# A change to a kernel

A Trainium2 kernel in raw Bass. Each change is traced through the code before it is run; then its result is given, and at the end why.

## The inputs

From the reference program:

~~~python
D_MODEL = 1024
BATCH = 1
SEQ = 512
DEPTH = 2
HEAD_DIM = 64
D_MIX = D_MODEL
DIFF_WIDTH = D_MIX // 2
DIFF_HEADS = DIFF_WIDTH // (2 * HEAD_DIM)
SWA_WIDTH = D_MIX - DIFF_WIDTH
SWA_HEADS = SWA_WIDTH // HEAD_DIM
SWA_KV_HEADS = 2
SWA_GROUP = SWA_HEADS // SWA_KV_HEADS
WINDOW = 128
BLOCK = 128
ROPE_THETA = 10000.0
D_FF = -(-8 * D_MODEL // (3 * 256)) * 256
EPS = 1e-6
NEG = -1e30
DQ_DIFF = DIFF_HEADS * 2 * HEAD_DIM
DK_DIFF = DIFF_HEADS * 2 * HEAD_DIM
DV_DIFF = DIFF_HEADS * 2 * HEAD_DIM
DQ_SWA = SWA_HEADS * HEAD_DIM
DK_SWA = SWA_KV_HEADS * HEAD_DIM
DV_SWA = SWA_KV_HEADS * HEAD_DIM
SPLITS = tuple(np.cumsum([DQ_DIFF, DK_DIFF, DV_DIFF, DQ_SWA, DK_SWA])[:].tolist())
D_IN_PROJ = DQ_DIFF + DK_DIFF + DV_DIFF + DQ_SWA + DK_SWA + DV_SWA
kernel_name = "hymba_diffattn_swa_sink_sandwich_adaln"
_drawn_inputs = setup_inputs
def setup_inputs(seed: int = 0) -> dict:
    key = jax.random.key(seed)
    ks = jax.random.split(key, 20)
    f32 = jnp.float32
    nrm = lambda k, shape, s: jax.random.normal(k, shape, f32) * s
    gain = lambda k, shape: 1.0 + 0.02 * jax.random.normal(k, shape, f32)
    return {
        "x": nrm(ks[0], (BATCH, SEQ, D_MODEL), 1.0),
        "c": nrm(ks[1], (BATCH, D_MODEL), 1.0),
        "ada_w": nrm(ks[2], (DEPTH, D_MODEL, 6 * D_MODEL), 0.5 * D_MODEL ** -0.5),
        "ada_b": nrm(ks[3], (DEPTH, 6 * D_MODEL), 0.02),
        "g_mix_pre": gain(ks[4], (DEPTH, D_MODEL)),
        "g_mix_post": gain(ks[5], (DEPTH, D_MODEL)),
        "g_ffn_pre": gain(ks[6], (DEPTH, D_MODEL)),
        "g_ffn_post": gain(ks[7], (DEPTH, D_MODEL)),
        "w_in": nrm(ks[8], (DEPTH, D_MODEL, D_IN_PROJ), D_MODEL ** -0.5),
        "lambda_q1": nrm(ks[9], (DEPTH, HEAD_DIM), 0.1),
        "lambda_k1": nrm(ks[10], (DEPTH, HEAD_DIM), 0.1),
        "lambda_q2": nrm(ks[11], (DEPTH, HEAD_DIM), 0.1),
        "lambda_k2": nrm(ks[12], (DEPTH, HEAD_DIM), 0.1),
        "subln_g": gain(ks[13], (DEPTH, 2 * HEAD_DIM)),
        "sinks": nrm(ks[14], (DEPTH, SWA_HEADS), 0.5),
        "w_out": nrm(ks[15], (DEPTH, D_MIX, D_MODEL), D_MIX ** -0.5),
        "w_gate": nrm(ks[16], (DEPTH, D_MODEL, D_FF), D_MODEL ** -0.5),
        "w_up": nrm(ks[17], (DEPTH, D_MODEL, D_FF), D_MODEL ** -0.5),
        "w_down": nrm(ks[18], (DEPTH, D_FF, D_MODEL), D_FF ** -0.5),
    }
def setup_inputs(seed=0):
    import zlib
    import numpy as np
    out = dict(_drawn_inputs(seed))
    spreads = {}
    factors = {'g_mix_pre': 6.206,
     'g_mix_post': 5.997,
     'g_ffn_pre': 5.162,
     'g_ffn_post': 6.918,
     'lambda_q1': 8.0,
     'lambda_k1': 3.756,
     'lambda_q2': 3.335,
     'lambda_k2': 2.902,
     'subln_g': 6.787,
     'sinks': 8.0}
    for name, (base, spread) in spreads.items():
        noise = np.random.default_rng([zlib.crc32(name.encode()), seed]).standard_normal(out[name].shape)
        drawn = base * np.exp(spread * noise) if base else spread * noise
        out[name] = __import__('jax').numpy.asarray(drawn.astype(out[name].dtype))
    for name, factor in factors.items():
        out[name] = (out[name] * factor).astype(out[name].dtype)
    return out
~~~

## The kernel

This version passes the check below. Parts that the changes do not touch are left out, as marked.

~~~python
from contextlib import ExitStack
import math
import concourse.bass as bass
from concourse import mybir
F32 = mybir.dt.float32
F32R = mybir.dt.float32r
BF16 = mybir.dt.bfloat16
ALU = mybir.AluOpType
ACT = mybir.ActivationFunctionType
AX_X = mybir.AxisListType.X
P = 128
NEG = -1e30
EPS = 1e-6
HEAD = 64
PAIRS = 11
U_FFN = 13
U_DOWN = U_FFN + 2 * PAIRS
UNITS = U_DOWN + PAIRS
def mixer_steps():
    steps = [("swa", i, j) for i in range(4) for j in range(4)]
    for group in range(2):
        steps += [("diff", i, 2 * group + h) for i in range(4) for h in range(2)]
    return steps
STEPS = mixer_steps()
N_STEPS = len(STEPS)
N_DIFF = sum(kind == "diff" for kind, _, _ in STEPS)
N_SWA = N_STEPS - N_DIFF
def products(unit, tile):
    return [("group", unit, tile), ("group_end", unit, tile)]
# ... lines 30 to 37 stand in the diff
            tl.append(("turn_x", n - 2, 0))
        if n < 4:
            tl += products(second, n)
        if pre and n >= 2:
            tl.append(("h", n - 2, 0))
        if pre and 1 <= n <= 4:
            tl.append(("square_x", n - 1, 0))
        if n < 4:
            tl.append(("square_y", n, 0))
        if pre and 1 <= n <= 4:
            tl.append(("norm", n - 1, 0))
        if n < 4:
            tl.append(("update", n, 0))
        tl += behind.get(n, [])
    return tl
def split(unit):
    return [("split", unit, 0), ("split", unit, 1)]
FIRST_UNITS = (products(1, 0) + products(0, 2) + [("turn_qk", 0, 0), ("evac", 0, 2)] + products(1, 1) + products(1, 2)
               + [("turn_qk", 0, 1)])
# ... lines 57 to 88 stand in the diff
            out.append(("scores", n, 0))
        if is_step(n - 1, ("diff",)):
# ... lines 91 to 98 stand in the diff
        if is_step(n - 2):
            kind, i, h = STEPS[n - 2]
            out.append(("values", n - 2, 0))
# ... lines 102 to 105 left out
        for m in (n - 3, n - 4):
            late = m in late_turn
            if is_step(m) and (m == n - 4) == late and (STEPS[m][0], STEPS[m][2]) in (("swa", 3), ("diff", 3)):
# ... lines 109 to 128 stand in the diff
    for u, t in [(2, 3)] + [(u, t) for u in range(3, 9) for t in range(4)]:
        end = back(n, LATE)
        chunk = {2: 1, 4: 2, 8: 4}.get(u)
        before = {3: 1, 5: 2}.get(u)
# ... lines 133 to 142 left out
    for t in range(4):
        middle = front(n) + back(n, LATE)
        end = front(n + 1) + back(n + 1, LATE)
# ... lines 146 to 157 left out
def hymba_kernel(nc, x, c, ada_w, ada_b, g_mix_pre, g_mix_post, g_ffn_pre, g_ffn_post, w_in,
                 lambda_q1, lambda_k1, lambda_q2, lambda_k2, subln_g, sinks, w_out,
                 w_gate, w_up, w_down, rope, out):
    _, SEQ, D = x.shape
    DEPTH = w_in.shape[0]
    F = w_gate.shape[2]
    T = SEQ // P
    K = D // P
    FB = F // P
# ... lines 167 to 169 left out
    UNIT = 2048
    assert T == 4 and K == 8 and SH == 8 and UNITS % 2 == 0 and FB == 2 * PAIRS
    LAM_INIT = [0.8 - 0.6 * math.exp(-0.3 * layer) for layer in range(DEPTH)]
# ... lines 173 to 179 stand in the diff
        return ([(*item, 0) for item in (into_mixer() if layer else prologue()) + MIXER[layer]]
                + [(*item, 1) for item in into_ffn(layer == 0)])
    with ExitStack() as ctx:
        def sb(name, shape, dt=F32):
            return ctx.enter_context(nc.sbuf_tensor(name, shape, dt))
        def sem(name):
            return ctx.enter_context(nc.semaphore(name))
# ... lines 187 to 189 left out
        wide = sb("wide", [P, FB * SEQ])
# ... lines 191 to 197 left out
        ada_acc = sb("ada_acc", [P, 1024])
# ... lines 199 to 208 left out
        ones = sb("ones", [P, P])
        c_sb = sb("c_sb", [P, 3, K])
# ... lines 211 to 235 left out
        first_bias = scr[:, :, :].rearrange("p s n -> p (s n)")
        ps = ctx.enter_context(nc.psum_tensor("ps", [P, 8, 512], F32))
        BS, BT, BO = 4, 6, 7
# ... lines 239 to 242 left out
        ada_in = [sem(f"ada_in{s}") for s in range(5)]
        first_bias_in = sem("first_bias_in")
        ada_block_in = sem("ada_block_in")
        gg_in = [sem(f"gg_in{s}") for s in range(2)]
        consts = sem("consts")
# ... lines 248 to 253 stand in the diff
        lo_done = sem("lo_done")
        unit_done = sem("unit_done")
# ... lines 256 to 268 left out
        turned = sem("turned")
        turn_free = sem("turn_free")
# ... lines 271 to 282 left out
        ada_done = sem("ada_done")
        late_summed = sem("late_summed")
        late_mod_ready = sem("late_mod_ready")
        gate_ready = sem("gate_ready")
        up_ready = sem("up_ready")
# ... lines 288 to 293 left out
        turn_use = {"gains": 1}
        for layer in range(DEPTH):
            for kind, a, b, _ in timeline(layer):
                if kind in ("turn_qk", "turn_o", "probs"):
                    turn_use[layer, kind, a, b] = len(turn_use) + 1
# ... lines 299 to 310 stand in the diff
        CHUNK_OF = {0: 0, 2: 1, 4: 2, 6: 3, 8: 4}
        BARE = (1, 3, 5, 7, 9, 10, 11)
        def wait_unit_end(eng, layer, u):
# ... lines 314 to 323 left out
            elif u < U_DOWN:
                done = FB * layer + 2 * ((u - U_FFN) // 2) + 2
# ... lines 326 to 339 left out
        def step_keys(n):
            kind, i, _ = STEPS[n]
            return (min(i, 1) + 1) * P if kind == "swa" else (i + 1) * P
        def rows(w, k0, k1):
# ... lines 344 to 364 left out
        block = ctx.enter_context(nc.Block())
        @block.sync
        def _(sp):
# ... lines 368 to 376 left out
            def load_ada(layer, col, done):
                sp.wait_ge(ada_done, done)
                sp.dma_start(ada_raw[:, :, :], ada_w[layer].rearrange("(p k) n -> p k n", k=K)[:, :, bass.ds(col, 256)])\
                    .then_inc(ada_block_in, 16)
                sp.dma_start(ada_bias[0:1, :], ada_b[layer:layer + 1, bass.ds(col, 256)]).then_inc(ada_block_in, 16)
            def load_post_gain(layer, s):
                if layer:
                    sp.wait_ge(x_updated, into(layer, 0) - 4 * (1 - s))
                sp.dma_start(gg[:, s, :], (g_mix_post, g_ffn_post)[s][layer].partition_broadcast(P)).then_inc(gg_in[s], 16)
            sp.dma_start(c_sb[:, 0, :], c.rearrange("a (p k) -> (a p) k", k=K)).then_inc(c_in, 16)
            for t in range(2):
# ... lines 388 to 394 stand in the diff
                if b == 0:
                    sp.wait_ge(consts, 1)
                    sp.dma_start(first_bias[0:1, :], ada_b[0:1, 0:2048]).then_inc(first_bias_in, 16)
                    for layer in range(DEPTH):
                        r = GAINS * layer
                        sp.dma_start(gain_rows[r:r + K, :], g_mix_pre[layer].rearrange("(k p) -> k p", p=P)).then_inc(small_in, 16)
                        sp.dma_start(gain_rows[r + K:r + 2 * K, :], g_ffn_pre[layer].rearrange("(k p) -> k p", p=P))\
                            .then_inc(small_in, 16)
                        sp.dma_start(gain_rows[r + 2 * K:r + GAINS, :], subln_g[layer:layer + 1, :]).then_inc(small_in, 16)
                    for q, v in enumerate((lambda_q1, lambda_q2, lambda_k1, lambda_k2)):
                        sp.dma_start(lam_v[:, q], v.partition_broadcast(P)).then_inc(small_in, 16)
                    sp.dma_start(sink[:, 0, :], sinks.rearrange("l h -> (l h)").partition_broadcast(P)).then_inc(small_in, 16)
                    sp.dma_start(rope_sb[:, :, :], rope.rearrange("(t p) n -> p t n", p=P)).then_inc(small_in, 16)
                if b == 4:
                    for t in range(2, T):
                        sp.dma_start(x_sb[:, t, :], x[0, t * P:(t + 1) * P, :]).then_inc(x_in[t], 16)
# ... lines 411 to 413 left out
            for layer in range(DEPTH):
                load_unit(layer, 2)
# ... lines 416 to 423 stand in the diff
                        load_post_gain(layer, 1)
                def load_gate_up(w, u, p, done):
                    sp.wait_ge(lo_done, done)
                    dst = slot(w_raw, u).rearrange("p (k n) -> p k n", k=K)
# ... lines 428 to 443 stand in the diff
                    dst = slot(w_raw, u).rearrange("p (k n) -> p k n", k=2)
                    sp.dma_start(dst, w_down[layer, bass.ds(d * 256, 256), :].rearrange("(k p) n -> p k n", p=P))\
# ... lines 446 to 451 stand in the diff
                    if layer + 1 < DEPTH:
                        load_ada(layer + 1, i * 256 + 1024 * 4, i + (ada_count(layer + 1, 4, 0) - 1))
                load_down(U_DOWN + 1, 9, 2 * (g0 + 8))
# ... lines 455 to 458 left out
            for t in range(T):
                sp.wait_ge(x_updated, 8 * DEPTH - 4 + t + 1)
                sp.dma_start(out[0, t * P:(t + 1) * P, :], x_sb[:, t, :]).then_inc(out_done, 16)
            sp.wait_ge(out_done, 16 * T)
        @block.gpsimd
        def _(pool):
            chain = [0]
            def link(ins):
                chain[0] += 1
                ins.then_inc(pool_chain, 1)
                pool.wait_ge(pool_chain, chain[0])
# ... lines 470 to 487 left out
            def item(layer, kind, a, b, stage):
                if kind == "square_y":
                    pool.wait_ge(y_squared, 2 * (into(layer, stage) - 4 + a + 1))
                    inverse_root(rstd[:, a, 0:1], ssq[:, a, 0:1], ALU.add, ssq[:, a, 1:2], 1).then_inc(y_rstd, 1)
                if kind == "square_x":
                    pool.wait_ge(x_squared, into(layer, stage) + a + 1)
                    inverse_root(rstd[:, a, 1:2], ssq[:, a, 2:3], ALU.mult, 1.0, 1).then_inc(x_rstd, 1)
                if kind == "finish_diff":
                    pool.wait_ge(od_squared, 8 * layer + 4 * b + a + 1)
                    link(inverse_root(dsq[:, 1, :], dsq[:, 0, :], ALU.mult, 1.0 / P, 2))
                    pool.tensor_tensor(dsq[:, 2, :], dsq[:, 1, :], zinv[:, a % 2, 2 * b:2 * b + 2], ALU.mult)\
                        .then_inc(od_scale, 1)
# ... lines 500 to 503 left out
        def _(act):
# ... lines 505 to 512 left out
            def item(layer, kind, a, b, stage):
# ... lines 514 to 601 left out
                if kind == "turn_o":
                    act.wait_ge(turned, turn_use[layer, kind, a, b])
                    tok = slice(a * P, (a + 1) * P)
# ... lines 605 to 612 left out
            for layer in range(DEPTH):
# ... lines 614 to 621 left out
                done = FB * layer
# ... lines 623 to 625 left out
                def pair_hi(i, p0):
                    act.wait_ge(up_ready, i * 2 + (done + 2 * p0))
                    act.wait_ge(unit_in[0], i * 16 + loads_landed(layer, U_FFN + 2 * p0 + 1))
                    half_hi(0, 0)
                    half_hi(0, 1)
                    sigmoids(i * 2, done + 2 * p0 + 1, done + 2 * p0 - 1)
                    act.wait_ge(gate_ready, i * 2 + (done + 2 * p0 + 2))
# ... lines 633 to 642 stand in the diff
                    s = 2 * (d % 2)
                    act.activation(gT_hi[:, s:s + 2, :], wide[:, bass.ds(i * 1024 + d * 1024, 1024)]
# ... lines 645 to 648 left out
                act.wait_ge(gate_ready, done + 22)
                act.wait_ge(unit_in[U_DOWN % 2], loads_landed(layer, U_DOWN))
                down_hi(0, 0)
                wait_unit_end(act, layer, U_DOWN - 1)
# ... lines 653 to 660 left out
                act.wait_ge(unit_in[U_DOWN % 2], loads_landed(layer, U_DOWN + 10))
# ... lines 662 to 665 left out
        def _(pe):
            def product(out_ap, a_hi, a_lo, b_hi, b_lo, start, stop):
                pe.matmul(out_ap, a_lo, b_hi, start=start, stop=False)
                pe.matmul(out_ap, a_hi, b_lo, start=False, stop=False)
                return pe.matmul(out_ap, a_hi, b_hi, start=False, stop=stop)
# ... lines 671 to 678 stand in the diff
            def ada_sum(layer, j):
                pe.wait_ge(ada_done, ada_count(layer, j, 3))
                if j in (2, 5):
                    for half in range(2):
                        take_bank(turn_use[layer, j, half])
# ... lines 684 to 697 stand in the diff
                        at = slice(256 * k, 256 * (k + 1))
                        ins = product(ps[:, t, 0:256], hT_hi[:, k, tok], hT_lo[:, k, tok],
                                      slot(w_hi, u)[:, at], slot(w_lo, u)[:, at], k == 0, k == K - 1)
                    if half:
                        ins.then_inc(proj_ready, 1)
                elif u <= 8:
                    first = u % 2 == 1
# ... lines 705 to 718 left out
                elif u <= 10:
                    bank = t + 4 * (u - 9)
# ... lines 721 to 726 left out
                    elif half == 0 and t == 2:
                        pe.wait_ge(turn_free, turn_use[layer, "turn_o", 3, 1])
# ... lines 729 to 735 left out
                elif u >= U_DOWN:
                    d = u - U_DOWN
# ... lines 738 to 743 stand in the diff
                                      False, d == PAIRS - 1 and k == 1)
                    if half and d == PAIRS - 1:
                        ins.then_inc(y_ready, 1)
                    elif half and t == 3:
                        ins.then_inc(unit_done, 1)
                else:
# ... lines 750 to 755 stand in the diff
                                      False, u == 12 and k == 1)
                    if half and u == 12:
# ... lines 758 to 760 left out
            def block_product(bank, u, f, tok, ready):
                for k in range(K):
                    at = slice(256 * k + P * f, 256 * k + P * (f + 1))
                    ins = product(ps[:, bank, tok], slot(w_hi, u)[:, at], slot(w_lo, u)[:, at],
                                  hT_hi[:, k, tok], hT_lo[:, k, tok], k == 0, k == K - 1)
# ... lines 766 to 771 stand in the diff
                    pe.transpose(ps[:, BT, 0:n_rows], gain_rows[:, :], ident[0:n_rows, 0:n_rows]).then_inc(turned, 1)
                if kind == "late_sum":
                    pe.wait_ge(ada_done, ada_count(layer, a, 3))
                    pe.wait_ge(x_updated, into(layer, 1) - 4 + 1)
                    sum_columns(BS).then_inc(late_summed, 1)
# ... lines 777 to 786 left out
                if kind == "ada_sum":
                    ada_sum(layer, a)
                if kind in ("group", "group_end"):
# ... lines 790 to 801 stand in the diff
                    pe.wait_ge(rotated, r + 1)
                    src = [rot[:, r % 2, j * P:(j + 1) * P] for j in range(1 if a == 0 else 4)]
                    for j, s in enumerate(src):
                        ins = pe.transpose(ps[:, BT, j * P:(j + 1) * P], s, ident[:, :])
                    ins.then_inc(turned, 1)
                if kind == "scores":
                    what, i, h = STEPS[a]
                    chunk = 1 if what == "swa" else 2 if h < 2 else 4
                    pe.wait_ge(turn_free, turn_use[layer, "turn_qk", chunk, i])
# ... lines 811 to 827 left out
                if kind == "probs":
# ... lines 829 to 834 left out
                    blocks = step_keys(a) // P
# ... lines 836 to 879 left out
            for layer in range(DEPTH):
                for kind, a, b, stage in timeline(layer):
                    item(layer, kind, a, b, stage)
                done = FB * layer
                g0 = UNITS * layer + U_FFN
                def pair(i, p0):
                    for up, free in ((0, gate_free), (1, gated)):
                        pe.wait_ge(lo_done, i * 4 + 2 * (g0 + 2 * p0 + up + 1))
# ... lines 888 to 909 stand in the diff
                                ins = product(ps[:, t + 4 * half, :], gT_hi[:, s + k, tok], gT_lo[:, s + k, tok],
# ... lines 911 to 918 stand in the diff
                    down_unit(i * 2, 2)
            for kind, a, b, stage in timeline(DEPTH):
                item(DEPTH, kind, a, b, stage)
        @block.vector
        def _(dve):
            chain = [0]
            def link(ins, i=None):
                chain[0] += 1
                ins.then_inc(dve_chain, 1)
                dve.wait_ge(dve_chain, chain[0] if i is None else i + chain[0])
            def half_lo(u, half):
                h = slice(1024 * half, 1024 * (half + 1))
                dve.tensor_tensor(slot(w_lo, u)[:, h], slot(w_raw, u)[:, h], slot(w_hi, u)[:, h].bitcast(F32),
                                  ALU.subtract).then_inc(lo_done, 1)
            def split_lo(layer, u, half):
                dve.wait_ge(hi_done, 2 * (UNITS * layer + u) + half + 1)
                half_lo(u, half)
            def ada_block(raw, bias, acc, i=None, rows=range(K)):
                for k in rows:
                    ins = dve.scalar_tensor_tensor(out=acc, in0=raw[:, k, :], scalar=c_sb[:, 2, k:k + 1],
                                                   in1=bias if k == 0 else acc, op0=ALU.mult, op1=ALU.add)
                    if k < K - 1:
                        link(ins, i)
                if rows[-1] == K - 1:
                    ins.then_inc(ada_done, 1)
# ... lines 944 to 946 left out
            def ada_out(layer, j):
                s = 2 * (j // 3)
                if j in (2, 5):
                    dve.wait_ge(gg_in[j // 3], 16 * (layer + 1))
                    for half in range(2):
                        col = slice(512 * half, 512 * (half + 1))
                        dve.wait_ge(turned, turn_use[layer, j, half])
                        dve.tensor_tensor(gg[:, j // 3, col], ps[:, BT, :], gg[:, j // 3, col], ALU.mult)\
                            .then_inc(turn_free, 1)
                    return
                dve.wait_ge(turned, turn_use[layer, j, 0])
                if j in (0, 3):
                    dve.tensor_copy(mod[:, layer, s, :], ps[:, BT, 0:K]).then_inc(turn_free, 1)
                else:
                    scale_out(layer, j // 3, BT).then_inc(turn_free, 1)
            def item(layer, kind, a, b, stage):
                if kind == "small":
# ... lines 964 to 972 left out
                    ins.then_inc(turn_free, 1)
                    dve.wait_ge(lam_exp, 1)
                    for m in range(DEPTH):
                        link(dve.scalar_tensor_tensor(out=neg_lam[:, m:m + 1], in0=lam[:, 1, DEPTH + m:DEPTH + m + 1],
                                                      scalar=-LAM_INIT[m], in1=lam[:, 1, m:m + 1],
# ... lines 978 to 997 stand in the diff
                    dve.wait_ge(late_summed, layer + 1)
                    scale_out(layer, 1, BS).then_inc(late_mod_ready, 1)
                if kind == "update":
# ... lines 1001 to 1008 left out
                    for half in range(2):
                        col = slice(512 * half, 512 * (half + 1))
                        ins = dve.scalar_tensor_tensor(out=w[:, col], in0=ps[:, a + 4 * half, :], scalar=rstd[:, a, 0:1],
# ... lines 1012 to 1018 left out
                if kind == "h":
                    dve.wait_ge(h_ready, into(layer, stage) + a + 1)
                    tok = slice(a * P, (a + 1) * P)
# ... lines 1022 to 1099 left out
                if kind == "turn_o":
                    dve.wait_ge(oT_hi_ready, 8 * layer + 4 * b + a + 1)
                    tok = slice(a * P, (a + 1) * P)
                    src = ps[:, BT, :].rearrange("p (j n) -> p j n", j=4)
                    if b:
                        dve.scalar_tensor_tensor(out=hT_lo[:, 0:4, tok], in0=src, scalar=gain[:, layer, 2 * K:GAINS],
                                                 in1=hT_hi[:, 0:4, tok].bitcast(F32), op0=ALU.mult, op1=ALU.subtract)\
                            .then_inc(turn_free, 1)
                    else:
                        dve.tensor_tensor(gT_lo[:, :, tok], src, gT_hi[:, :, tok].bitcast(F32), ALU.subtract)\
                            .then_inc(turn_free, 1)
# ... lines 1111 to 1117 stand in the diff
                done = FB * layer
                def silu_gate(f, i, count):
                    dve.wait_ge(gate_sigmoid, i + (count + f))
                    dve.tensor_tensor(silu[:, f, :], ps[:, f, :], silu[:, f, :], ALU.mult).then_inc(gate_free, 1)
                def multiply(f, i, p, up_count, free_count):
                    dve.wait_ge(gate_free, i * 2 + (free_count + f))
                    dve.wait_ge(up_ready, i * 2 + (up_count + f))
                    dve.tensor_tensor(wide[:, bass.ds((i + p) * 2 * SEQ + f * SEQ, SEQ)], silu[:, f, :],
                                      ps[:, 4 + f, :], ALU.mult).then_inc(gated, 1)
                silu_gate(0, 0, done + 1)
# ... lines 1128 to 1171 stand in the diff
                        dve.wait_ge(hi_done, i * 2 + (2 * u + half + 1))
                        half_lo(U_DOWN + d, half)
                    s = 2 * (d % 2)
                    dve.wait_ge(g_hi_done, i + (PAIRS * layer + d + 1))
# ... lines 1176 to 1188 stand in the diff
                    if layer + 1 < DEPTH:
                        loop_ada(i, layer + 1, 4, 0, 1, i * (K - 1))
# ... lines 1191 to 1206 left out
def kernel(**inputs):
# ... lines 1208 to 1213 left out
    for name in _INS:
        a = _np.ascontiguousarray(inputs[name])
        arrays[f"in_{name}_dram"] = a
        args.append(nc.dram_tensor(f"in_{name}_dram", a.shape, _mybir.dt.from_np(a.dtype), kind="ExternalInput").ap())
    table = rope_table(inputs["x"].shape[1])
    arrays["rope_dram"] = table
    args.append(nc.dram_tensor("rope_dram", table.shape, _mybir.dt.float32, kind="ExternalInput").ap())
    shape, dtype = _OUT
    args.append(nc.dram_tensor("out_dram", shape, _mybir.dt.from_np(_np.dtype(dtype)), kind="ExternalOutput").ap())
# ... lines 1223 to 1225 left out
~~~

## The check

Each version is built for the chip and then run in the instruction-level simulator with its race detector on. The run must end, and the outputs must be finite and agree with the reference within bounds. A version can fail by a data race, a semaphore race, a deadlock, NaN or inf, wrong values, a read of memory that it has not written, or a refusal by the build. The simulator fills memory that was never written with NaN and refuses most reads of bytes that still belong to an earlier tile.

## Change 1, to the kernel above

~~~diff
--- before.py
+++ after.py
@@ -30,8 +30,8 @@
 def transition(first, second, pre, behind, late_sum=False):
     tl = []
     for n in range(6 if pre else 4):
-        if n < 4:
-            tl += products(first, n)
+        for t in ((0, 1), (2,), (3,), (), (), ())[n]:
+            tl += products(first, t)
         if late_sum and n == 1:
             tl.append(("late_sum", 4, 0))
         if pre and n >= 2:
@@ -57,32 +57,36 @@
 LAST_TILE = products(0, 3) + [("evac", 0, 3)] + products(1, 3) + [("turn_qk", 0, 2), ("turn_qk", 0, 3)]
 def into_mixer():
     tiles = products(0, 0) + [("evac", 0, 0)] + products(0, 1) + [("evac", 0, 1)]
-    return transition(UNITS - 2, UNITS - 1, True, {3: split(0), 4: tiles + split(1), 5: FIRST_UNITS + LAST_TILE})
+    return transition(UNITS - 2, UNITS - 1, True,
+                      {2: split(0), 4: tiles + split(1), 5: FIRST_UNITS + LAST_TILE})
 def prologue():
     tl = []
     for t in range(2):
         tl += [("square_x", t, 0), ("norm", t, 0), ("turn_x", t, 0)]
-    tl += [(kind, 0, b) for b in range(4) for kind in ("ada", "ada_end")]
-    tl += [("small", 0, 0), ("ada_sum", 0, 0), ("split", 0, 0)]
+    tl += [("ada", 0, q) for q in range(4)] + [("small", 0, 0)] + [("ada", 0, q) for q in range(4, 16)]
+    tl += [("ada_sum", 0, 0), ("split", 0, 0)]
     for t in range(2, 4):
         tl += [("square_x", t, 0), ("norm", t, 0)]
-    tl += [(kind, 1, b) for b in range(4) for kind in ("ada", "ada_end")] + [("split", 0, 1), ("ada_sum", 1, 0)]
+    tl += [("ada", 1, q) for q in range(16)] + [("split", 0, 1), ("ada_sum", 1, 0)]
     tl += [("turn_x", 2, 0), ("turn_x", 3, 0), ("h", 0, 0)] + products(0, 0) + [("h", 1, 0), ("evac", 0, 0)]
     tl += products(0, 1) + [("evac", 0, 1)] + split(1) + [("h", 2, 0)] + FIRST_UNITS + [("h", 3, 0)] + LAST_TILE
     return tl
 def into_ffn(late_sum):
-    return transition(11, 12, True, {3: split(13), 4: [("gate_half", 0, 0)] + split(14),
-                                     5: [("up_half", 0, 0), ("gate_half", 1, 0), ("up_half", 1, 0)]}, late_sum)
+    def half(kind, tokens):
+        return [(kind, tokens, 0), (kind, tokens, 1)]
+    return transition(11, 12, True, {2: split(13), 4: [("gate_half", 0, 0)] + split(14),
+                                     5: [("gate_half", 0, 1)] + half("up_half", 0) + half("gate_half", 1)
+                                        + half("up_half", 1)}, late_sum)
 def mixer(first):
     tl = split(2)
-    ada_units = (2, 2, 3, 3, 3, 3, 5, 5, 5, 5, 6, 6, 6, 6, 7, 7, 9, 9, 9, 9, 10, 10, 10, 10)
-    ada_units = ada_units if first else ()
-    ada = iter([(kind, j, b) for j in range(2, 5) for b in range(4) for kind in ("ada", "ada_end")] if first else ())
+    ada = iter([("ada", j, q) for j in range(2, 5) for q in range(16)] if first else ())
     sums = [] if first else [4]
     def is_step(n, kinds=("swa", "diff")):
         return 0 <= n < N_STEPS and STEPS[n][0] in kinds
     def front(n):
         out = []
+        if is_step(n - 3, ("diff",)) and STEPS[n - 3][2] % 2:
+            out.append(("scale_diff", STEPS[n - 3][1], STEPS[n - 3][2] // 2))
         if is_step(n - 2):
             out.append(("probs", n - 2, 0))
         if is_step(n):
@@ -91,8 +95,6 @@
             out.append(("combine", n - 1, 0))
         if is_step(n - 1, ("swa",)) and STEPS[n - 1][2] == 3:
             out.append(("sinks", STEPS[n - 1][1], 0))
-        if is_step(n - 3, ("diff",)) and STEPS[n - 3][2] % 2:
-            out.append(("scale_diff", STEPS[n - 3][1], STEPS[n - 3][2] // 2))
         return out
     def back(n, late_turn=()):
         out = []
@@ -109,20 +111,25 @@
                 out.append(("turn_o", STEPS[m][1], int(STEPS[m][0] == "diff")))
         return out
     LATE = (7,)
+    def next_ada():
+        item = next(ada, None)
+        if item:
+            tl.append(item)
+            if item[2] == 15:
+                sums.append(item[1])
     def group(u, t, middle, end):
+        tl.append(("group", u, t))
+        tl.extend(middle)
+        if u in (3, 5, 6, 7, 9, 10):
+            next_ada()
+        tl.append(("group_end", u, t))
         if sums and u < 9:
             end = end + [("ada_sum", sums.pop(), 0)]
-        tl.append(("group", u, t))
-        tl.extend(middle)
-        tl.append(("group_end", u, t))
+        tl.extend(end)
         if t < 2:
             tl.append(("split", u + 1, t))
-        tl.extend(end)
-        if t < ada_units.count(u):
-            item = next(ada)
-            tl.append(item)
-            if item[0] == "ada_end" and item[2] == 3:
-                sums.append(item[1])
+        if u in (3, 5, 6, 7, 9, 10):
+            next_ada()
     for t in range(3):
         group(2, t, [], ([("turn_qk", 1, t - 2)] if t >= 2 else []) + [("evac", 1, t)])
     n = 0
@@ -173,7 +180,7 @@
     GAINS = 2 * K + 1
     SMALL = 16 * (3 * DEPTH + 6)
     MIXER = [mixer(layer == 0) for layer in range(DEPTH)]
-    FFN_PAIRS = [(0, 2, 0, 5, 2), (2, 2, 1, 0, 2), (4, 2, 1, 1, 2), (6, 2, 1, 2, 2), (8, 2, 1, 3, 2)]
+    FFN_PAIRS = [(1, 2, 0, 5), (3, 2, 1, 0), (5, 2, 1, 1), (7, 2, 1, 2)]
     def timeline(layer):
         if layer == DEPTH:
             return [(*item, 0) for item in transition(UNITS - 2, UNITS - 1, False, {})]
@@ -248,6 +255,8 @@
         pool_chain = sem("pool_chain")
         dve_chain = sem("dve_chain")
         c_exp = sem("c_exp")
+        c_act_ready = sem("c_act_ready")
+        pe_ada_done = sem("pe_ada_done")
         lam_sums = sem("lam_sums")
         lam_exp = sem("lam_exp")
         hi_done = sem("hi_done")
@@ -299,12 +308,18 @@
                 if kind == "ada_sum":
                     for half in range(2 if a == 2 else 1):
                         turn_use[layer, a, half] = len(turn_use) + 1
-            for _, _, ahead, j, _ in FFN_PAIRS:
+            for ahead, j in [pairs[2:] for pairs in FFN_PAIRS] + [(1, 3)]:
                 if layer + ahead < DEPTH:
                     for half in range(2 if j in (2, 5) else 1):
                         turn_use[layer + ahead, j, half] = len(turn_use) + 1
+        PE_BLOCKS = (1, 3, 5)
+        def wide_block(n):
+            return wide[:, (n % 5) * UNIT:(n % 5 + 1) * UNIT].rearrange("p (k n) -> p k n", k=K)
         def ada_count(layer, j, b):
-            return 24 * layer + 4 * j + b + 1
+            n = 24 * layer + 4 * j + b
+            return n + 1 - sum(m <= n for m in PE_BLOCKS)
+        def ada_landed(layer, j, b):
+            return 32 * (24 * layer + 4 * j + b + 1 - 8)
         def loads_landed(layer, u):
             n = u // 2 + 1 + sum(v % 2 == u % 2 and v <= u for v in (3, 4, 7, 8))
             return 16 * ((UNITS // 2 + 2) * layer + n)
@@ -388,7 +403,8 @@
                 sp.dma_start(x_sb[:, t, :], x[0, t * P:(t + 1) * P, :]).then_inc(x_in[t], 16)
             for b in range(8):
                 if b >= 5:
-                    sp.wait_ge(ada_done, b - 4)
+                    n = b - 5
+                    sp.wait_ge(*(pe_ada_done, PE_BLOCKS.index(n) + 1) if n in PE_BLOCKS else (ada_done, ada_count(0, 0, n)))
                 dst = wide[:, (b % 5) * UNIT:(b % 5 + 1) * UNIT].rearrange("p (k n) -> p k n", k=K)
                 sp.dma_start(dst, ada_w[0].rearrange("(p k) n -> p k n", k=K)[:, :, 256 * b:256 * (b + 1)])\
                     .then_inc(ada_in[b % 5], 16)
@@ -416,8 +432,8 @@
                 for kind, a, b in MIXER[layer]:
                     if kind == "split" and b == 0 and a + 1 < U_FFN:
                         load_unit(layer, a + 1)
-                    if kind == "ada":
-                        load_ada(layer, 1024 * a + 256 * b, ada_count(layer, a, b) - 1)
+                    if kind == "ada" and b % 4 == 0:
+                        load_ada(layer, 1024 * a + 64 * b, ada_count(layer, a, b // 4) - 1)
                     if kind == "group" and (a, b) == (2, 1):
                         if layer == 0:
                             load_post_gain(0, 0)
@@ -428,16 +444,19 @@
                     sp.dma_start(dst, rows(w[layer], 0, K)[:, :, bass.ds(p * 256, 256)]).then_inc(unit_in[u % 2], 16)
                 g0 = UNITS * layer + U_FFN
                 load_gate_up(w_gate, U_FFN, 0, 2 * (g0 - 1))
-                for p0, pairs, ahead, j, blocks in FFN_PAIRS:
+                load_gate_up(w_up, U_FFN + 1, 0, 2 * g0)
+                load_gate_up(w_gate, U_FFN, 1, 2 * (g0 + 1))
+                if layer + 1 < DEPTH:
+                    load_post_gain(layer + 1, 0)
+                def load_pair(i, p0, of, j):
+                    load_gate_up(w_up, U_FFN + 1, i + p0, i * 4 + 2 * (g0 + 2 * p0))
+                    load_gate_up(w_gate, U_FFN, i + (p0 + 1), i * 4 + 2 * (g0 + 2 * p0 + 1))
+                    for b in range(2 if of < DEPTH else 0):
+                        load_ada(of, i * 512 + (1024 * j + 256 * b), i * 2 + (ada_count(of, j, b) - 1))
+                for p0, pairs, ahead, j in FFN_PAIRS:
                     with sp.Fori(0, pairs) as i:
-                        load_gate_up(w_up, U_FFN + 1, i + p0, i * 4 + 2 * (g0 + 2 * p0))
-                        load_gate_up(w_gate, U_FFN, i + (p0 + 1), i * 4 + 2 * (g0 + 2 * p0 + 1))
-                        if layer + ahead < DEPTH:
-                            for e in range(blocks):
-                                load_ada(layer + ahead, i * (256 * blocks) + (1024 * j + 256 * e),
-                                         i * blocks + (ada_count(layer + ahead, j, e) - 1))
-                    if p0 == 0 and layer + 1 < DEPTH:
-                        load_post_gain(layer + 1, 0)
+                        load_pair(i, p0, layer + ahead, j)
+                load_pair(0, 9, layer + 1, 3)
                 load_gate_up(w_up, U_FFN + 1, 10, 2 * (g0 + 20))
                 def load_down(u, d, done):
                     sp.wait_ge(lo_done, done)
@@ -446,6 +465,9 @@
                         .then_inc(unit_in[u % 2], 16)
                 g0 = UNITS * layer + U_DOWN
                 load_down(U_DOWN, 0, 2 * (g0 - 1))
+                if layer + 1 < DEPTH:
+                    for b in (2, 3):
+                        load_ada(layer + 1, 1024 * 3 + 256 * b, ada_count(layer + 1, 3, b) - 1)
                 with sp.Fori(0, 4) as i:
                     load_down(U_DOWN + 1, i * 2 + 1, i * 4 + 2 * g0)
                     load_down(U_DOWN, i * 2 + 2, i * 4 + 2 * (g0 + 1))
@@ -633,10 +655,8 @@
                     act.wait_ge(unit_in[1], i * 16 + loads_landed(layer, U_FFN + 2 * p0 + 2))
                     half_hi(1, 0)
                     half_hi(1, 1)
-                for p0, pairs, _, _, _ in FFN_PAIRS:
-                    skip = int(p0 == 0)
-                    with act.Fori(0, pairs - skip) as i:
-                        pair_hi(i, p0 + skip)
+                with act.Fori(0, 9) as i:
+                    pair_hi(i, 1)
                 def down_hi(i, d):
                     for half in range(2):
                         half_hi(U_DOWN + d, half)
@@ -671,8 +691,8 @@
             def take_bank(use):
                 if use > 1:
                     pe.wait_ge(turn_free, use - 1)
-            def sum_columns(bank):
-                for k in range(K):
+            def sum_columns(bank, columns=range(K)):
+                for k in columns:
                     ins = pe.matmul(ps[:, bank, k:k + 1], ada_acc[:, k * P:(k + 1) * P], ones[:, 0:1],
                                     start=True, stop=True)
                 return ins
@@ -684,14 +704,33 @@
                         pe.matmul(ps[:, BT, :], ones[:, :], ada_acc[:, 512 * half:512 * (half + 1)],
                                   start=True, stop=True).then_inc(turned, 1)
                 else:
-                    take_bank(turn_use[layer, j, 0])
-                    sum_columns(BT).then_inc(turned, 1)
+                    of_pe = PE_BLOCKS if layer == 0 else ()
+                    if 4 * j not in [n - n % 4 for n in of_pe]:
+                        take_bank(turn_use[layer, j, 0])
+                    sum_columns(BT, [k for k in range(K) if 4 * j + k // 2 not in of_pe]).then_inc(turned, 1)
+            def pe_ada(n):
+                j = n // 4
+                if n == min(m for m in PE_BLOCKS if m // 4 == j):
+                    take_bank(turn_use[0, j, 0])
+                pe.wait_ge(ada_in[n % 5], 16 * (n // 5 + 1))
+                pe.wait_ge(c_act_ready, 1)
+                pe.wait_ge(first_bias_in, 16)
+                for m in range(2):
+                    out_ap = ps[:, BT, 2 * (n % 4) + m:2 * (n % 4) + m + 1]
+                    pe.matmul(out_ap, first_bias[0:1, 256 * n + P * m:256 * n + P * (m + 1)], ones[0:1, 0:1],
+                              start=True, stop=False)
+                    for k in range(K):
+                        ins = pe.matmul(out_ap, wide_block(n)[:, k, P * m:P * (m + 1)], c_sb[:, 2, k:k + 1],
+                                        start=False, stop=k == K - 1)
+                ins.then_inc(pe_ada_done, 1)
             def group(layer, u, t, half):
                 tok = slice(t * P, (t + 1) * P)
                 if u >= U_DOWN:
                     layer -= 1
-                if t == 0 and half == 0:
+                if t == 0 and half == 0 and u in (3, 4, 7, 8):
                     pe.wait_ge(lo_done, 2 * (UNITS * layer + u + 1))
+                elif t == 0 and (u < 11 or half == 0):
+                    pe.wait_ge(lo_done, 2 * (UNITS * layer + u) + half + 1)
                 if u == 0:
                     pe.wait_ge(h_split, into(layer, 0) + t + 1)
                     for k in range(4 * half, 4 * half + 4):
@@ -738,6 +777,8 @@
                     if t == 0 and half == 0:
                         pe.wait_ge(g_lo_done, PAIRS * layer + d + 1)
                     for k in range(2):
+                        if t == 0 and half == 0 and k:
+                            pe.wait_ge(lo_done, 2 * (UNITS * layer + u + 1))
                         s = 2 * (d % 2) + k
                         ins = product(ps[:, t + 4 * half, :], gT_hi[:, s, tok], gT_lo[:, s, tok],
                                       rhs512(w_hi, u, 2 * k + half), rhs512(w_lo, u, 2 * k + half),
@@ -750,6 +791,8 @@
                     if half == 0 and t == 0 and u == 11:
                         pe.wait_ge(turn_free, turn_use[layer, "turn_o", 3, 1])
                     for k in range(2):
+                        if t == 0 and half == 0 and k:
+                            pe.wait_ge(lo_done, 2 * (UNITS * layer + u + 1))
                         kk = 2 * (u - 11) + k
                         ins = product(ps[:, t + 4 * half, :], hT_hi[:, kk, tok], hT_lo[:, kk, tok],
                                       rhs512(w_hi, u, 2 * k + half), rhs512(w_lo, u, 2 * k + half),
@@ -766,6 +809,8 @@
                 if ready is not None:
                     ins.then_inc(ready, 1)
             def item(layer, kind, a, b, stage):
+                if kind == "ada" and layer == 0 and a < 2 and b % 4 == 0 and 4 * a + b // 4 in PE_BLOCKS:
+                    pe_ada(4 * a + b // 4)
                 if kind == "small":
                     pe.wait_ge(small_in, SMALL)
                     n_rows = DEPTH * GAINS
@@ -790,12 +835,11 @@
                     group(layer, a, b, int(kind == "group_end"))
                 if kind in ("gate_half", "up_half"):
                     up = int(kind == "up_half")
-                    if a == 0:
+                    if (a, b) == (0, 0):
                         pe.wait_ge(lo_done, 2 * (UNITS * layer + U_FFN + up + 1))
                     pe.wait_ge(h_split, into(layer, 1) + 2 * (a + 1))
                     tok = slice(256 * a, 256 * (a + 1))
-                    for f in range(2):
-                        block_product(4 * up + f, U_FFN + up, f, tok, None if a == 0 else up_ready if up else gate_ready)
+                    block_product(4 * up + b, U_FFN + up, b, tok, None if a == 0 else up_ready if up else gate_ready)
                 if kind == "turn_qk":
                     take_bank(turn_use[layer, kind, a, b])
                     r = rotation(layer, a, b)
@@ -888,22 +932,27 @@
                         for f in range(2):
                             pe.wait_ge(free, i * 2 + (done + 2 * p0 - 1 + f))
                             block_product(4 * up + f, U_FFN + up, f, slice(0, SEQ), up_ready if up else gate_ready)
-                for p0, pairs, ahead, j, _ in FFN_PAIRS:
-                    skip = int(p0 == 0)
-                    with pe.Fori(0, pairs - skip) as i:
-                        pair(i, p0 + skip)
+                for p0, pairs, ahead, j in FFN_PAIRS:
+                    with pe.Fori(0, pairs) as i:
+                        pair(i, p0)
                     if layer + ahead < DEPTH:
                         ada_sum(layer + ahead, j)
+                pair(0, 9)
                 pair(0, 10)
+                if layer + 1 < DEPTH:
+                    ada_sum(layer + 1, 3)
                 g0 = UNITS * layer + U_DOWN
+                last_sum = turn_use[layer + 1, 3, 0] if layer + 1 < DEPTH else turn_use[layer, 5, 1]
                 def down_unit(i, d):
                     pe.wait_ge(lo_done, i * 2 + 2 * (g0 + d + 1))
                     pe.wait_ge(g_lo_done, i + (PAIRS * layer + d + 1))
                     s = 2 * (d % 2)
                     for k in range(2):
-                        for t in (2, 3, 0, 1):
+                        for t in (3, 0, 1, 2):
                             if d == 0 and (k, t) == (0, 0):
                                 pe.wait_ge(gated, done + FB)
+                            if d == 0 and (k, t) == (0, 2):
+                                pe.wait_ge(turn_free, last_sum)
                             tok = slice(t * P, (t + 1) * P)
                             u = U_DOWN + d
                             for half in range(2):
@@ -911,8 +960,6 @@
                                               rhs512(w_hi, u, 2 * k + half), rhs512(w_lo, u, 2 * k + half),
                                               d == 0 and k == 0, False)
                     ins.then_inc(unit_done, 1)
-                last_sum = turn_use[layer + 1, 3, 0] if layer + 1 < DEPTH else turn_use[layer, 5, 1]
-                pe.wait_ge(turn_free, last_sum)
                 down_unit(0, 0)
                 with pe.Fori(0, 4) as i:
                     down_unit(i * 2, 1)
@@ -978,20 +1025,22 @@
                                                       op0=ALU.add, op1=ALU.subtract))
                 if kind == "split":
                     split_lo(layer, a, b)
-                if kind in ("ada", "ada_end"):
+                if kind == "ada":
+                    block, part = b // 4, b % 4
                     if layer == 0 and a < 2:
-                        n = 4 * a + b
-                        if kind == "ada":
+                        n = 4 * a + block
+                        if n in PE_BLOCKS:
+                            return
+                        if part == 0:
                             dve.wait_ge(ada_in[n % 5], 16 * (n // 5 + 1))
                             if n == 0:
                                 dve.wait_ge(first_bias_in, 16)
-                        raw = wide[:, (n % 5) * UNIT:(n % 5 + 1) * UNIT].rearrange("p (k n) -> p k n", k=K)
-                        bias = first_bias[:, 256 * n:256 * (n + 1)]
+                        raw, bias = wide_block(n), first_bias[:, 256 * n:256 * (n + 1)]
                     else:
-                        if kind == "ada":
-                            dve.wait_ge(ada_block_in, 32 * (ada_count(layer, a, b) - 8))
+                        if part == 0:
+                            dve.wait_ge(ada_block_in, ada_landed(layer, a, block))
                         raw, bias = ada_raw[:, :, :], ada_bias[:, :]
-                    ada_block(raw, bias, ada_acc[:, 256 * b:256 * (b + 1)], rows=range(4) if kind == "ada" else range(4, K))
+                    ada_block(raw, bias, ada_acc[:, 256 * block:256 * (block + 1)], rows=range(2 * part, 2 * part + 2))
                 if kind == "ada_sum":
                     ada_out(layer, a)
                 if kind == "late_sum":
@@ -1111,7 +1160,8 @@
             dve.wait_ge(c_exp, 1)
             link(dve.tensor_scalar(c_sb[:, 1, :], c_sb[:, 1, :], 1.0, None, ALU.add))
             link(dve.reciprocal(c_sb[:, 2, :], c_sb[:, 1, :]))
-            link(dve.tensor_tensor(c_sb[:, 2, :], c_sb[:, 2, :], c_sb[:, 0, :], ALU.mult))
+            dve.tensor_tensor(c_sb[:, 2, :], c_sb[:, 2, :], c_sb[:, 0, :], ALU.mult).then_inc(c_act_ready, 1)
+            dve.wait_ge(c_act_ready, 1)
             for layer in range(DEPTH):
                 for kind, a, b, stage in timeline(layer):
                     item(layer, kind, a, b, stage)
@@ -1128,44 +1178,32 @@
                 silu_gate(1, 0, done + 1)
                 split_lo(layer, U_FFN + 2, 0)
                 split_lo(layer, U_FFN + 2, 1)
-                blocks = FFN_PAIRS[0][4]
-                for b in range(blocks):
-                    item(layer, "ada", 5, b, 1)
-                    item(layer, "ada_end", 5, b, 1)
                 multiply(0, 0, 0, done + 1, done + 1)
                 multiply(1, 0, 0, done + 1, done + 1)
                 def loop_ada(i, of, j, b, blocks, li):
-                    dve.wait_ge(ada_block_in, i * (32 * blocks) + 32 * (ada_count(of, j, b) - 8))
+                    dve.wait_ge(ada_block_in, i * (32 * blocks) + ada_landed(of, j, b))
                     ada_block(ada_raw[:, :, :], ada_bias[:, :], ada_acc[:, bass.ds(i * (256 * blocks) + 256 * b, 256)], li)
-                def pair_lo(i, p0, of, j, blocks, b0):
-                    per = (K - 1) * blocks
-                    li = i * per
-                    start = chain[0]
+                PER_PAIR = 2 * (K - 1)
+                def pair_lo(i, p0, of, j, b=0):
+                    li = i * PER_PAIR
                     hi = 2 * (UNITS * layer + U_FFN + 2 * p0 + 1)
                     for half in range(2):
                         dve.wait_ge(hi_done, i * 4 + (hi + half + 1))
                         half_lo(0, half)
-                    if blocks:
-                        loop_ada(i, of, j, b0, blocks, li)
+                    if of < DEPTH:
+                        loop_ada(i, of, j, b, 2, li)
                     for f in range(2):
                         silu_gate(f, i * 2, done + 2 * p0 + 1)
-                    for half in range(2):
-                        dve.wait_ge(hi_done, i * 4 + (hi + 2 + half + 1))
-                        half_lo(1, half)
-                    if blocks:
-                        loop_ada(i, of, j, b0 + 1, blocks, li)
+                    if p0 == 10:
+                        down_lo(0, 0)
+                    else:
+                        for half in range(2):
+                            dve.wait_ge(hi_done, i * 4 + (hi + 2 + half + 1))
+                            half_lo(1, half)
+                    if of < DEPTH:
+                        loop_ada(i, of, j, b + 1, 2, li)
                     for f in range(2):
                         multiply(f, i, p0, done + 2 * p0 + 1, done + 2 * p0 + 1)
-                    assert chain[0] - start == per
-                    return per
-                for p0, pairs, ahead, j, blocks in FFN_PAIRS:
-                    skip = int(p0 == 0)
-                    with_ada = layer + ahead < DEPTH
-                    with dve.Fori(0, pairs - skip) as i:
-                        per = pair_lo(i, p0 + skip, layer + ahead, j, blocks if with_ada else 0, skip * blocks)
-                    chain[0] += (pairs - skip - 1) * per
-                    if with_ada:
-                        ada_out(layer + ahead, j)
                 def down_lo(i, d):
                     u = UNITS * layer + U_DOWN + d
                     for half in range(2):
@@ -1176,13 +1214,16 @@
                     dve.tensor_tensor(gT_lo[:, s:s + 2, :], wide[:, bass.ds(i * 1024 + d * 1024, 1024)]
                                       .rearrange("p (k n) -> p k n", k=2), gT_hi[:, s:s + 2, :].bitcast(F32),
                                       ALU.subtract).then_inc(g_lo_done, 1)
-                split_lo(layer, U_DOWN - 1, 0)
-                split_lo(layer, U_DOWN - 1, 1)
-                silu_gate(0, 0, done + 21)
-                silu_gate(1, 0, done + 21)
-                down_lo(0, 0)
-                multiply(0, 0, 10, done + 21, done + 21)
-                multiply(1, 0, 10, done + 21, done + 21)
+                for p0, pairs, ahead, j in FFN_PAIRS:
+                    with dve.Fori(0, pairs) as i:
+                        pair_lo(i, p0, layer + ahead, j)
+                    if layer + ahead < DEPTH:
+                        chain[0] += (pairs - 1) * PER_PAIR
+                        ada_out(layer + ahead, j)
+                pair_lo(0, 9, layer + 1, 3)
+                pair_lo(0, 10, layer + 1, 3, 2)
+                if layer + 1 < DEPTH:
+                    ada_out(layer + 1, 3)
                 down_lo(0, 1)
                 with dve.Fori(0, 4) as i:
                     down_lo(i * 2, 2)
~~~

### Trace

1. Hunks in order.
- `transition`: products of `first` now run as tiles (0,1), (2), (3) at n = 0, 1, 2.
- `into_mixer`/`into_ffn`: split(0) and split(13) move from n=3 to n=2, and the half items are cut by f.
- `prologue`: ada items become quarters q = 0..15.
- `mixer`: `ada_units` goes; `next_ada` is called inside and after each group of units 3, 5, 6, 7, 9, 10, and `scale_diff` moves.
- `FFN_PAIRS`: four loops plus pairs 9 and 10.
- New semaphores `c_act_ready` and `pe_ada_done`; `PE_BLOCKS = (1, 3, 5)`; `ada_count` is reworked and `ada_landed` is new.
- SP: the `wide` reload waits, the `load_ada` triggers, the FFN loads.
- ACT: one loop of 9.
- PE: `pe_ada` into bank BT, `sum_columns` by column, half-unit `lo_done` waits, t order (3,0,1,2).
- DVE: quarter `ada_block`, `c_act_ready`, `pair_lo`.

2. Counts first. `ada_count` subtracts PE blocks: for layer 0, n=0 gives 1, n=2 gives 2, n=4 gives 3, n=6 gives 4, n=7 gives 5. DVE returns early for n = 1, 3, 5 and increments `ada_done` only where `rows[-1] == K - 1`, which is part 3 (rows 6, 7). So five increments come from the prologue. The first `load_ada` (j=2, block 0) waits 6-1 = 5. `ada_landed(0,2,0)` = 32*(9-8) = 32, matching two DMAs of 16. The counts agree.

3. Does the reload of `wide` overtake a reader? b=5 waits for n=0 with `ada_done` 1; b=6 waits for n=1 with `pe_ada_done` 1; b=7 waits for n=2 with `ada_done` 2. Block 5 is in slot 0 and PE waits `ada_in[0]` at 16*2. Each reader has its own counter, so the slots are covered.

4. Can `pe_ada` spoil bank BT (6)? `small` transposes into BT before q=4. Block 1 starts with `take_bank(turn_use[0, 0, 0])`; the gains are use 1 and this sum is use 2, so it waits `turn_free` >= 1, which the DVE `small` item supplies. Blocks 1 and 3 write columns 2,3 and 6,7; `ada_sum` writes 0,1,4,5. The Trainium skill's PSUM page says a first matmul clears bits and not data; every column's nine-matmul group ends before the next group starts, so the finished columns survive. For block 5, the take is use 3 after `ada_out(0,0)`. Operands are fp32 from SBUF: lhsT [1,128] with rhs [1,1], then [128,128] with [128,1]. These are legal.

5. `c_sb[:, 2]` is read by PE after `pe.wait_ge(c_act_ready, 1)`, and DVE waits for the same increment before its own reads. The first bias is covered by `pe.wait_ge(first_bias_in, 16)`. Later writers of `scr` are in omitted lines, so its end of life cannot be judged here.

6. Mixer items of layer 0. There are 3*16 = 48 items, and six units of four groups with two calls each give 48 if every group of those units is made (the call lines are omitted; the unit/tile loop for 2 to 8 is printed). Unit 3 takes j=2 q=0..7, and unit 5 takes q=8..15. In group (5,3) the trailing `next_ada()` takes q=15 and does `sums.append(2)`.

7. Group (6,0) next. Its order is: `tl.append(("group", 6, 0))`, middle, then `next_ada()` because 6 is in the list. That item is ("ada", 3, 0). Only then come `group_end`, and `end = end + [("ada_sum", sums.pop(), 0)]`. So the first quarter of j=3 is ahead of the sum for j=2. Does it touch the same bytes?

8. DVE at ("ada", 3, 0): block 0, part 0, rows 0 and 1, `acc = ada_acc[:, 0:256]`. With k=0, `in1=bias`, so the old contents are replaced. PE at `ada_sum(0, 2)`: waits `ada_done` >= `ada_count(0,2,3)` = 12-2+... counted: n=11, 12-3 = 9. It then multiplies `ones` by `ada_acc[:, 512*half:512*(half+1)]`, and half 0 reads columns 0:512. The bytes overlap in columns 0:256 on all partitions.

9. Does anything hold DVE until PE has read? DVE's only new wait there is `dve.wait_ge(ada_block_in, ada_landed(0, 3, 0))`, which is 32*(13-8) = 160. SP issues that load after `ada_done` >= `ada_count(0,3,0)-1` = 9, the end of DVE's own block 11. No part of this chain names PE's sum. The link waits are DVE's own chain.

10. Could an indirect PE signal close it? PE walks the same timeline, so everything it signals up to `group_end` precedes its `ada_sum`. DVE items before ("ada",3,0) wait on PE items before `ada_sum`. The handshake that would order the two is `dve.wait_ge(turned, turn_use[layer, j, half])` in `ada_out`, and that is now after the DVE write. In the old text the sum was put in `end` and the next ada item followed `tl.extend(end)`, so DVE passed `ada_out` before overwriting; that order is lost here.

11. Could PE instead be ordered after the DVE write, leaving only wrong values? PE's wait in the sum is `ada_done` 9, reached before q=0 of j=3; the next `ada_done` increment comes at q=3. The `lo_done` wait in `group_end` (6,0) asks 2*6+1+1 = 14, supplied by split(6,1) placed in group (5,1), earlier than the write. The `take_bank` wait covers the preceding BT use. With n=13 at (6,0), `back` has no `turn_o` (steps 10 and 9 are not h=3). The printed lines give no wait on a later DVE increment, though parts of `values` are omitted. The two accesses are therefore unordered: DVE writes `ada_acc[:, 0:256]` while PE may still have to read it.

12. The other sums. j=3 finishes at (7,3) and is summed in (8,0), a unit with no ada; j=4 begins at (9,0), after DVE's `ada_out(0,3)`. That hand-over is ordered. Layer 1 has `sums = [4]` with no ada items. The fault occurs once, for j=2 in layer 0.

13. FFN briefly. `pair_lo` makes 2*7 = 14 links, equal to `PER_PAIR`; two trips add 14 afterwards, so the chain is right. Pairs 1..8, 9 and 10 cover the old 1..10. `load_ada` for j=3 blocks 2 and 3 is issued after the first down load and consumed in `pair_lo(0, 10, layer + 1, 3, 2)`. That down load waits `lo_done` 2*(g0-1), met by the second half of the last up unit but one, before DVE's wait for block 2. No cycle appears.

14. `down_unit` defers `last_sum` to t=2, whose half 1 is bank 6 = BT; t=3, 0, 1 use banks 3, 7, 0, 4, 1, 5. The wait stands ahead of the BT write. In `into_mixer`, split(0) at n=2 follows tile 3 of unit 44, the user of the same slot.

15. Weighing: one fault stands, the early ("ada", 3, 0) write to `ada_acc` against PE's `ada_sum(0, 2)` read. A detector should report it as unordered accesses; wrong gate values in columns 0:256 are the consequence if it went unreported. The forecast is a data race.

Verdict before the run: it fails with a data race (chance of passing: 7 in 100).

### Result

The version failed with a data race.

~~~text
RaceCondition: Single-core race (core 0)
WRITE(ada_acc) without proper synchronization with prior op READ(ada_acc) which is PE instruction #626, but this WRITE is only synchronized with PE instructions through #615.
Prior Instruction I-3031 :  PE Matmult wait:S[turn_free]>=29 out=[dt.float32@ps_set+3072:[[4096, 128], [1, 512]]] in=[dt.float32@ada_acc_set:[[1024, 128], [1, 512]], dt.float32@ones_set:[[128, 128], [1, 128]]] start_tensor_calc=True stop_tensor_calc=True tile_size=(128, 128) tile_position=(0, 0)  update:S[turned]++1
Current Instruction I-8048 : DVE TensorScalarPtr wait:S[ada_block_in]>=160 out=[dt.float32@ada_acc_set:[[1024, 128], [1, 256]]] in=[dt.float32@ada_raw_set:[[2048, 128], [1, 256]], dt.float32@c_sb_set+16:[[24, 128], [1, 1]], dt.float32@ada_bias_set:[[256, 128], [1, 256]]] op0=AluOpType.mult reverse0=False op1=AluOpType.add reverse1=False apply_transpose=False is_tensor_scalar_addr=False is_scalar_tensor_tensor=True is_tensor_tensor_scan=False negate_second_output=False  update:S[dve_chain]++1
~~~

## Trying a fix

Step 9 found it. PE Matmult I-3031 (#626), reading 512 columns of `ada_acc`, is the sum for j=2; DVE I-8048, waiting `ada_block_in` >= 160, is `("ada", 3, 0)` writing 256. DVE knows PE only through #615. The sum must come first.

~~~diff
--- before.py
+++ after.py
@@ -121,5 +121,6 @@
         tl.append(("group", u, t))
         tl.extend(middle)
-        if u in (3, 5, 6, 7, 9, 10):
+        early = not sums
+        if early and u in (3, 5, 6, 7, 9, 10):
             next_ada()
         tl.append(("group_end", u, t))
@@ -130,5 +131,6 @@
             tl.append(("split", u + 1, t))
         if u in (3, 5, 6, 7, 9, 10):
-            next_ada()
+            for _ in range(1 if early else 2):
+                next_ada()
     for t in range(3):
         group(2, t, [], ([("turn_qk", 1, t - 2)] if t >= 2 else []) + [("evac", 1, t)])
~~~

In group (6, 0) both quarters now follow `ada_sum`, so DVE passes its `turned` waits before it overwrites `ada_acc`. All 48 items are still placed, and quarter 15 keeps its place. SP now issues the load of unit 8 before that ada load, which likely adds no cycle. The chief risk is a second fault hidden behind the first, in the FFN or the layer hand-over. Chance of passing: 84 in 100.

The patched version passed the check.

The run confirms that the missing order of DVE's write after PE's read was the fault, and the check found no second fault behind it; the patched version was not run on a chip. The patch cures the fault. It gives up the overlap of one quarter, ("ada", 3, 0), which no longer stands between the halves of group (6,0); its load trigger moves later too. All other calls keep their places, and no printed line shows another place to mend.

## Why change 1 failed

The rule comes from code and message: DVE's refill of bytes of `ada_acc` must be ordered after PE's read of their old contents; for the sum of j=2 the `turned` wait in `ada_out` gives that order. The passing kernel had it: `tl.extend(end)` came before `item = next(ada)`. The overview page of the Trainium skill calls unsynchronized access by independent engines a real hazard, so a chip could compute wrong gates; not run.

The trace in hindsight. The forecast was right, by the true cause; steps 7 to 10 decided it. Step 13 is false in "met by the second half of the last up unit but one": `2*(g0-1)` is met by unit U_DOWN-2 = 33, the gate unit of pair 10. Its half is split in `pair_lo(0, 9, ...)`, before the block 2 wait, so its conclusion stands. Step 11 takes n=13 at (6,0), though the lines advancing n are left out, and admits that parts of `values` are omitted; the message settles that nothing there ordered the pair. Step 5 left the end of life of `scr` open; the patched version's pass shows no fault there in the simulator.

To carry over. When producer items are moved earlier in a shared schedule, check each first write to a reused accumulator against the consumer of its previous contents: where that consumer is on another engine, some chain of waits must still order the write after its last read of the same bytes.
